# A change to a kernel

A Trainium2 kernel in Tile. Each change is traced through the code before it is run; then its result is given, and at the end why.

## The inputs

From the reference program:

~~~python
D_MODEL = 1024
BATCH = 1
SEQ = 1024
DEPTH = 2
CHUNK = 64
Q_BLOCK = 128
N_A_LAYERS = DEPTH // 2
N_B_LAYERS = DEPTH - N_A_LAYERS
HEAD_DIM = 64
FOX_HEADS = D_MODEL // HEAD_DIM
DIFF_HEADS = D_MODEL // (2 * HEAD_DIM)
DIFF_V_DIM = 2 * HEAD_DIM
D_FF = 2816
CONV_WIDTH = 3
ROPE_THETA = 10000.0
LN_EPS = 1e-5
RMS_EPS = 1e-5
DN_ALPHA = (2 * DEPTH) ** 0.25
DN_BETA = (8 * DEPTH) ** -0.25
kernel_name = 'yoco_fox_diffattn_convffn_deepnorm'
_drawn_inputs = setup_inputs
def setup_inputs(seed: int = 0) -> dict:
    key = jax.random.key(seed)
    ks = jax.random.split(key, 20)
    d = D_MODEL
    f32 = jnp.float32
    nrm = lambda k, shape, sc: jax.random.normal(k, shape, f32) * sc
    return {
        'x': jax.random.normal(ks[0], (BATCH, SEQ, d), f32),
        'a_w_in': nrm(ks[1], (N_A_LAYERS, d, 3 * d + FOX_HEADS), d ** -0.5),
        'a_b_f': jax.random.uniform(ks[2], (N_A_LAYERS, FOX_HEADS), f32, 1.0, 6.0),
        'a_w_out': nrm(ks[3], (N_A_LAYERS, d, d), DN_BETA * d ** -0.5),
        'kv_w': nrm(ks[4], (d, 2 * DIFF_HEADS * HEAD_DIM + DIFF_HEADS * DIFF_V_DIM), d ** -0.5),
        'b_w_q': nrm(ks[5], (N_B_LAYERS, d, 2 * DIFF_HEADS * HEAD_DIM), d ** -0.5),
        'b_lambda': nrm(ks[6], (N_B_LAYERS, 4, HEAD_DIM), 0.1),
        'b_subln_g': 1.0 + nrm(ks[7], (N_B_LAYERS, DIFF_V_DIM), 0.02),
        'b_w_out': nrm(ks[8], (N_B_LAYERS, DIFF_HEADS * DIFF_V_DIM, d), DN_BETA * d ** -0.5),
        'ffn_w_in': nrm(ks[9], (DEPTH, d, 2 * D_FF), d ** -0.5),
        'ffn_conv_w': nrm(ks[10], (DEPTH, CONV_WIDTH, 2 * D_FF), CONV_WIDTH ** -0.5),
        'ffn_conv_b': nrm(ks[11], (DEPTH, 2 * D_FF), 0.02),
        'ffn_w_out': nrm(ks[12], (DEPTH, D_FF, d), DN_BETA * D_FF ** -0.5),
        'ln_attn_g': 1.0 + nrm(ks[13], (DEPTH, d), 0.02),
        'ln_attn_b': nrm(ks[14], (DEPTH, d), 0.02),
        'ln_ffn_g': 1.0 + nrm(ks[15], (DEPTH, d), 0.02),
        'ln_ffn_b': nrm(ks[16], (DEPTH, d), 0.02),
    }
def setup_inputs(seed=0):
    import zlib
    import numpy as np
    out = dict(_drawn_inputs(seed))
    spreads = {}
    factors = {'b_subln_g': 8.0, 'ffn_conv_b': 5.87}
    for name, (base, spread) in spreads.items():
        noise = np.random.default_rng([zlib.crc32(name.encode()), seed]).standard_normal(out[name].shape)
        drawn = base * np.exp(spread * noise) if base else spread * noise
        out[name] = __import__('jax').numpy.asarray(drawn.astype(out[name].dtype))
    for name, factor in factors.items():
        out[name] = (out[name] * factor).astype(out[name].dtype)
    return out
~~~

## The kernel

This version passes the check below. Parts that the changes do not touch are left out, as marked.

~~~python
import math
from contextlib import ExitStack
import numpy as np
import concourse.bass as bass
from concourse import mybir
from concourse.masks import make_identity
from concourse._compat import with_exitstack
F32 = mybir.dt.float32
F32R = mybir.dt.float32r
AF = mybir.ActivationFunctionType
ALU = mybir.AluOpType
AX = mybir.AxisListType
PSUM = bass.MemoryType.PSUM
DRAM = bass.MemoryType.DRAM
P = 128
S = 1024
D = 1024
KT = D // P
NT = S // P
HD = 64
NHA = 16
NHB = 8
FF = 2816
NH = FF // P
# ... lines 25 to 28 left out
class Weave:
    def __init__(self):
        self.clock = 0.0
        self.at = {}
    def run(self, *streams):
        live = [dict(gen=g, total=t, ahead=a, done=0.0, cond=None) for g, t, a in streams]
        while live:
            best, when = None, None
            for st in live:
                r = st["cond"]() if st["cond"] else 0.0
                if r is None:
                    continue
                r = max(r, self.clock)
                key = (r, st["done"] / st["total"] - st["ahead"])
                if best is None or key < when:
                    best, when = st, key
            self.clock = when[0]
            best["cond"] = None
            c = next(best["gen"], None)
            if c is None:
                live.remove(best)
            elif callable(c):
                best["cond"] = c
            else:
                self.clock += c
                best["done"] += c
    def after(self, key, lat=0.0):
        return lambda: None if key not in self.at else self.at[key] + lat
def plain(gen):
    for _ in gen:
        pass
# ... lines 60 to 66 left out
def trunk_kernel(ctx, tc, A):
# ... lines 68 to 71 left out
    def pools(*names, side=None):
        st = ExitStack()
        kw = {"side": side} if side else {}
        return st, [st.enter_context(tc.tile_pool(name=n, bufs=1, reuse_waits="tile", **kw)) for n in names]
    const = ctx.enter_context(tc.tile_pool(name="const", bufs=1))
    wpool = ctx.enter_context(tc.tile_pool(name="wpool", bufs=3))
    sm = ctx.enter_context(tc.tile_pool(name="sm", bufs=6))
    psum = ctx.enter_context(tc.tile_pool(name="psum", bufs=2, space=PSUM))
    dram = ctx.enter_context(tc.tile_pool(name="dram", bufs=1, space=DRAM))
    ident = const.tile([P, P], F32, name="ident")
    make_identity(nc, ident)
    ident_r = const.tile([P, P], F32R, name="ident_r")
    nc.vector.tensor_copy(ident_r, ident)
    mask_f = const.tile([P, P], F32, name="mask_f")
    mask_a = const.tile([P, P], F32R, name="mask_a")
# ... lines 87 to 90 left out
    mask_b = const.tile([P, 64], F32R, name="mask_b")
# ... lines 92 to 94 left out
    mhalf = const.tile([P, 1], F32, name="mhalf")
    nc.gpsimd.memset(mhalf, -0.5)
    qk_scale = const.tile([P, 1], F32, name="qk_scale")
    nc.vector.memset(qk_scale[0:HD], -0.125)
    nc.vector.memset(qk_scale[HD:P], 1.0)
    xh = [None, None]
    xl = [None, None]
    def new_x(pool):
        for s in range(2):
            xh[s] = pool.tile([P, KT, 512], F32R, name=f"xh{s}", tag=f"xh{s}")
            xl[s] = pool.tile([P, KT, 512], F32R, name=f"xl{s}", tag=f"xl{s}")
    def xcols(parts, k, t0, n):
        s, o = divmod(t0, 512)
        return parts[s][:, k, o:o + n]
    def round_to(eng, out, in_):
        if eng == "act":
            nc.scalar.copy(out, in_)
        elif eng == "dve":
# ... lines 113 to 118 left out
    def split_w(src, eng, n=1024, into=None):
        raw = wpool.tile([P, n], F32, name="raw", tag="raw", bufs=2)
        nc.sync.dma_start(out=raw, in_=src)
        if into is None:
            into = (wpool.tile([P, n], F32R, name="whi", tag="whi"), wpool.tile([P, n], F32R, name="wlo", tag="wlo"))
        round_to(eng[0], into[0], raw)
        sub(eng[1], into[1], raw, f32(into[0]))
        return into
    def mm3_steps(ps, pairs, every, cost):
        n = 3 * len(pairs)
        i = 0
        for lh, ll, rh, rl in pairs:
            for a, b in ((lh, rh), (lh, rl), (ll, rh)):
                nc.tensor.matmul(ps, a, b, start=(i == 0), stop=(i == n - 1))
                i += 1
                if i % every == 0:
                    yield every * cost
    def mm3(ps, pairs):
        plain(mm3_steps(ps, pairs, 3, 0.0))
    def x_half(w, s):
        return [(w[0][:, k * P:(k + 1) * P], w[1][:, k * P:(k + 1) * P], xh[s][:, k, :], xl[s][:, k, :])
                for k in range(KT)]
    def layer_norm(y, g_bc, b_bc):
        st = sm.tile([P, 2, 6], F32, name="st", tag="st", bufs=3)
        for h in range(2):
            nc.vector.bn_stats(st[:, h, :], y[:, h * 512:(h + 1) * 512])
        mv = sm.tile([P, 2], F32, name="mv", tag="mv", bufs=3)
        nc.vector.bn_aggr(mv, st.rearrange("p a b -> p (a b)"))
        rs = sm.tile([P, 1], F32, name="rs", tag="rs", bufs=3)
        nc.gpsimd.tensor_scalar(rs, mv[:, 1:2], 1.0, EPS, ALU.mult, ALU.add)
        nc.gpsimd.tensor_tensor(rs, rs, mhalf, ALU.pow)
        nm = sm.tile([P, 1], F32, name="nm", tag="nm", bufs=3)
        nc.gpsimd.tensor_scalar(nm, mv[:, 0:1], rs, -1.0, ALU.mult, ALU.mult)
        nc.scalar.activation(y, y, AF.Identity, bias=nm, scale=rs)
        nc.vector.tensor_tensor(y, y, g_bc, ALU.mult)
        nc.vector.tensor_tensor(y, y, b_bc, ALU.add)
    def x_from(y, t):
        s, o = divmod(t * P, 512)
        for g in range(2):
            ps = psum.tile([P, 4, P], F32, name="tps", tag="T")
            for k in range(4):
                nc.tensor.transpose(ps[:, k, :], y[:, (4 * g + k) * P:(4 * g + k + 1) * P], ident)
            hi = xh[s][:, 4 * g:4 * g + 4, o:o + P]
            lo = xl[s][:, 4 * g:4 * g + 4, o:o + P]
            nc.scalar.copy(hi, ps)
# ... lines 164 to 214 stand in the diff
                for s in range(2):
# ... lines 216 to 223 stand in the diff
                        mm3(us[half][:, s * 512:(s + 1) * 512], x_half(ws[half], s))
            ts = []
            for half in range(2):
                c = i + half * NH
                u = us[half]
                t = fp.tile([P, S], F32, name="t", tag="t", bufs=3)
                nc.scalar.activation(t, u, AF.Identity, bias=cb[:, c:c + 1], scale=cw[:, 2, c:c + 1])
                for j in (1, 2):
                    nc.vector.scalar_tensor_tensor(t[:, j:], u[:, :S - j], cw[:, 2 - j, c:c + 1], t[:, j:],
                                                   ALU.mult, ALU.add)
                ts.append(t)
            nc.scalar.activation(ts[0], ts[0], AF.Silu)
            nc.vector.tensor_tensor(ts[0], ts[0], ts[1], ALU.mult)
            hi = fp.tile([P, S], F32R, name="hh", tag="hh", bufs=4)
            lo = fp.tile([P, S], F32R, name="hl", tag="hl", bufs=4)
            round_to("act", hi, ts[0])
            sub("gps", lo, ts[0], f32(hi))
            return hi, lo
        def down(c, hs, first, wide):
            ws = []
            for n, i in enumerate(c):
                into = None if n >= 2 else (fp.tile([P, D], F32R, name="w2hi", tag="w2hi", bufs=2),
                                            fp.tile([P, D], F32R, name="w2lo", tag="w2lo", bufs=2))
                ws.append(split_w(A["w2"][layer, i], ("act", "gps"), into=into))
            for t in range(NT):
                tt = slice(t * P, (t + 1) * P)
                if wide:
                    ps = psum.tile([P, S], F32, name="dn", tag="S")
                for h in range(2):
                    cc = slice(h * 512, (h + 1) * 512)
                    o = ps[:, cc] if wide else psum.tile([P, 512], F32, name="dn", tag="D" if h else "T")
                    mm3(o, [(hs[n][0][:, tt], hs[n][1][:, tt], ws[n][0][:, cc], ws[n][1][:, cc])
                            for n in range(len(c))])
                    if first:
                        nc.vector.scalar_tensor_tensor(Y[t][:, cc], Y[t][:, cc], ALPHA, o, ALU.mult, ALU.add)
                    elif not wide:
                        nc.vector.tensor_tensor(Y[t][:, cc], Y[t][:, cc], o, ALU.add)
                if wide:
                    nc.vector.tensor_tensor(Y[t], Y[t], ps, ALU.add)
                yield t
        chunks = [(2 * i, 2 * i + 1) for i in range(NH // 2 - 2)] + [tuple(range(NH - 4, NH))]
        prev = None
        for n, c in enumerate(chunks):
            hs = [hidden(c[0])]
            if prev:
# ... lines 269 to 274 stand in the diff
            new_x(xp)
# ... lines 276 to 282 stand in the diff
    def fox(xp, pool, top):
        oT_d = dram.tile([KT, P, S], F32, name="oTd")
        q_d = [dram.tile([HD, 2, S], F32R, name=f"qd{h}") for h in range(NHA)]
        k_d = [dram.tile([HD, 2, S], F32R, name=f"kd{h}") for h in range(NHA)]
        v_d = [dram.tile([P, 4, NT, P], F32R, name=f"vd{g}") for g in range(NHA // 4)]
        c_d = dram.tile([NHA, S], F32, name="cd")
        PT = 5
        scratch = lambda shape, nm: pool.tile(shape, F32, name=nm, tag="pt", bufs=PT)
        def load_x(s, k):
            raw = scratch([P, 512], "xraw")
            nc.sync.dma_start(out=raw, in_=A["xT"][:, k, s * 512:(s + 1) * 512])
# ... lines 294 to 301 stand in the diff
            src = A["av0"] if g == 0 else A["av"]
            wv = []
            for c in range(0, KT, per):
                m = min(per, KT - c) * n
                i = c // per if g == 0 else 2 * (g - 1) + c // per
                wv.append(split_w(src[i, :, :m], ("gps", "gps"), m))
                if g == 0 and c == 0:
                    for k in range(3):
                        load_x(0, k)
            if g == 0:
                for s, k in [(0, k) for k in range(3, KT)] + [(1, k) for k in range(KT)]:
                    load_x(s, k)
                bc_row(bf_bc, A["b_f"])
            def prs(t, ks):
                out = []
                for k in ks:
                    w, o = wv[k // per], (k % per) * n
                    out.append((xcols(xh, k, t * P, P), xcols(xl, k, t * P, P), w[0][:, o:o + n], w[1][:, o:o + n]))
                return out
            first = []
            if g == 0:
                first = [psum.tile([P, 512], F32, name="vp", tag="D" if t < 2 else "T") for t in range(4)]
                for k in range(KT):
                    for t in range(4):
                        (lh, ll, rh, rl), = prs(t, [k])
                        for i, (a, b) in enumerate(((lh, rh), (lh, rl), (ll, rh))):
                            nc.tensor.matmul(first[t][:, :n], a, b, start=k == 0 and i == 0, stop=k == KT - 1 and i == 2)
            for t in range(NT):
                if first:
                    ps = first.pop(0)
                    yield 24 * 116
                else:
                    ps = psum.tile([P, 512], F32, name="vp", tag="D")
                    yield from mm3_steps(ps[:, :n], prs(t, range(KT)), 8, 116 if g == 0 else 109)
                if g == 0:
                    nc.vector.tensor_tensor(fz[:, t, :], ps[:, 256:n], bf_bc, ALU.add)
                vt = const.tile([P, 4, 2, HD], F32R, name="vt", tag="vt", bufs=2)
# ... lines 339 to 344 left out
        def gates():
            n = NT * NHA
            z = fz.rearrange("p t h -> p (t h)")
            na, u, e, r, l = (scratch([P, n], f"g{i}") for i in range(5))
            nc.vector.scalar_tensor_tensor(na, z, -1.0, z, ALU.mult, ALU.min)
            nc.scalar.activation(e, na, AF.Exp)
            nc.vector.tensor_scalar(u, e, 1.0, None, ALU.add)
            nc.scalar.activation(l, u, AF.Ln)
            nc.vector.tensor_scalar(na, u, -1.0, None, ALU.add)
            nc.vector.tensor_tensor(e, e, na, ALU.subtract)
            nc.vector.reciprocal(r, u)
            nc.vector.tensor_tensor(e, e, r, ALU.mult)
            nc.vector.tensor_tensor(l, l, e, ALU.add)
            nc.vector.tensor_scalar(z, z, 0.0, None, ALU.min)
            nc.vector.tensor_tensor(z, z, l, ALU.subtract)
            ps = psum.tile([P, S], F32, name="gps", tag="S")
            for t in range(NT):
                nc.tensor.transpose(ps[:NHA, t * P:(t + 1) * P], fz[:, t, :], ident)
            ls = scratch([NHA, S], "ls")
            nc.vector.tensor_copy(ls, ps[:NHA, :])
            one = scratch([NHA, S], "one")
            nc.vector.memset(one, 1.0)
            c = scratch([NHA, S], "c")
            nc.vector.tensor_tensor_scan(out=c, data0=one, data1=ls, initial=0.0, op0=ALU.mult, op1=ALU.add)
            nc.sync.dma_start(out=c_d, in_=c)
        def qk(h):
            w = split_w(A["aqk"][h], ("gps", "gps"))
            hl = top.tile([P, 2, S], F32R, name="hl", tag="hl")
            for s in range(2):
                cs = slice(s * 512, (s + 1) * 512)
                ps = psum.tile([P, 512], F32, name="pj", tag="D")
                yield from mm3_steps(ps, x_half(w, s), 6, 216)
                nc.scalar.mul(hl[:, 0, cs], ps, qk_scale)
                nc.vector.scalar_tensor_tensor(hl[:, 1, cs], ps, qk_scale, f32(hl[:, 0, cs]), ALU.mult, ALU.subtract)
                move(out=q_d[h][:, :, cs], in_=hl[0:HD, :, cs])
                move(out=k_d[h][:, :, cs], in_=hl[HD:P, :, cs])
                end = W.clock
                if s == 1:
# ... lines 383 to 388 stand in the diff
            kb = pool.tile([P, S], F32R, name="kb", tag="kb", bufs=2)
            move(out=q2, in_=q_d[h].rearrange("p l s -> (p l) s"))
            for n, kk in enumerate((ka, kb)):
                move(out=kk, in_=k_d[h][:, n:n + 1, :].broadcast_to([HD, 2, S]))
            vv = pool.tile([P, NT, P], F32R, name="vv", tag="vv", bufs=3)
            move(out=vv, in_=v_d[h // 4][:, h % 4, :, :])
            cbc = pool.tile([P, S], F32, name="cbc", tag="cb", bufs=2)
            bc_row(cbc, c_d[h])
            if h % 2 == 0:
                oTs[h // 2] = pool.tile([P, S], F32, name="oT", tag="oT", bufs=2)
            return q2, ka, kb, cbc, vv, oTs[h // 2]
        def scores(i, q2, ka, kb, cbc):
            w = (i + 1) * P
            ps = psum.tile([P, S], F32, name="sc", tag="S")
            for c0 in range(0, w, 512):
                n = min(512, w - c0)
                dg = c0 + n == w
                nc.tensor.matmul(ps[:, c0:c0 + n], q2[:, i * P:w], ka[:, c0:c0 + n], start=True, stop=False)
                nc.tensor.matmul(ps[:, c0:c0 + n], q2[:, i * P:w], kb[:, c0:c0 + n], start=False, stop=not dg)
                if dg:
                    nc.tensor.matmul(ps[:, w - P:w], ident_r, mask_a, start=False, stop=True)
            pt = scratch([P, S], "pt")
            mn = sm.tile([P, 1], F32, name="mn", tag="mn")
            nc.vector.tensor_tensor_reduce(out=pt[:, :w], in0=ps[:, :w], in1=cbc[:, :w], op0=ALU.add,
                                           op1=ALU.min, scale=1.0, scalar=3e38, accum_out=mn)
            rs = sm.tile([P, 1], F32, name="rsum", tag="rsum")
            nc.scalar.activation(pt[:, :w], pt[:, :w], AF.Exp, bias=mn, scale=-1.0, accum_out=rs)
            rr = sm.tile([P, 1], F32, name="rr", tag="rr")
            nc.vector.reciprocal(rr, rs)
            nc.gpsimd.tensor_scalar(pt[:, :w], pt[:, :w], rr, 1.0, ALU.mult, ALU.mult)
            return pt
        def value(h, j, pts, vv, oT):
            pv = psum.tile([P, 256], F32, name="pv", tag="D")
# ... lines 422 to 442 left out
            for g in range(j + 1):
                if g >= 2:
                    yield lambda: wait[0][2]
                    down(*wait.pop(0)[:2])
# ... lines 447 to 449 left out
                wait.append((g, ts, r))
            while wait:
                yield lambda: wait[0][2]
                down(*wait.pop(0)[:2])
# ... lines 454 to 459 left out
            if h == NHA - 1:
                nc.sync.dma_start(out=oT_d[h // 2, :, c], in_=oT[:, c])
            elif h % 2 == 1 and j == NT // 2 - 1:
                nc.sync.dma_start(out=oT_d[h // 2], in_=oT)
        heads = {}
        def score_stream():
            for h in range(NHA):
                if h == 0:
                    yield W.after(("qk", 0), 7000)
                    heads[0] = load(0)
                q2, ka, kb, cbc, vv, oT = heads[h]
                for i in range(NT):
                    if i == 4 and h + 1 < NHA:
                        yield W.after(("qk", h + 1), 2000)
                        heads[h + 1] = load(h + 1)
                    u = h * 4 + i // 2
                    n = h * NT + i
                    if i % 2 == 0 and u >= 2:
                        yield W.after(("val", u - 2))
                    if n >= 2:
                        yield W.after(("sfree", n - 2))
                    W.at["sm", u, i % 2] = (scores(i, q2, ka, kb, cbc), W.clock)
                    cost = 108 * (i + 1) + 107
                    W.at["sfree", n] = W.clock + cost + 400 + 160 * (i + 1)
                    W.at["smt", u, i % 2] = W.clock + cost + 1500 + 600 * (i + 1)
                    yield cost
        def value_stream():
            for u in range(NHA * 4):
                h, j = divmod(u, 4)
                for q in range(2):
                    yield W.after(("smt", u, q))
                pts = [W.at["sm", u, q][0] for q in range(2)]
                yield from value(h, j, pts, heads[h][4], heads[h][5])
                W.at["val", u] = W.clock
        def dense():
            yield from v_group(0)
            gates()
            yield from qk(0)
            for g in range(4):
                nxt = v_group(g + 1) if g < 3 else iter(())
                for h in range(4 * g + 1, min(4 * g + 5, NHA)):
                    yield from take(nxt, 8)
                    if h == 4 * g + 4:
# ... lines 503 to 523 stand in the diff
            wv[0] = [split_w(A["bv"][2 * p + n], ("gps", "gps") if p > 1 else ("act", "dve")) for n in range(2)]
        for t in tiles:
            ps = psum.tile([P, 256], F32, name="vp", tag="D")
            prs = []
            for k in range(KT):
                w, o = wv[0][k // 4], (k % 4) * 256
                prs.append((xcols(xh, k, t * P, P), xcols(xl, k, t * P, P), w[0][:, o:o + 256], w[1][:, o:o + 256]))
            yield from mm3_steps(ps, prs, 8, 109)
            vt = const.tile([P, 2, 2, P], F32R, name="vt", tag="vt", bufs=2)
            src = ps.rearrange("p (h d) -> p h d", h=2)
            nc.scalar.copy(vt[:, :, 0, :], src)
            nc.vector.tensor_tensor(vt[:, :, 1, :], src, f32(vt[:, :, 0, :]), ALU.subtract)
# ... lines 536 to 547 stand in the diff
        bc_row(lp, A["lam"])
        lr = const.tile([P, 2], F32, name="lr")
        lj = big.tile([P, HD], F32, name="lj", tag="pt", bufs=5)
        for m in range(2):
            nc.vector.tensor_tensor_reduce(out=lj, in0=lp[:, 2 * m * HD:(2 * m + 1) * HD],
                                           in1=lp[:, (2 * m + 1) * HD:(2 * m + 2) * HD], op0=ALU.mult, op1=ALU.add,
                                           scale=1.0, scalar=0.0, accum_out=lr[:, m:m + 1])
        nc.scalar.activation(lr, lr, AF.Exp)
        nlam = const.tile([P, 1], F32, name="nlam")
        nc.vector.tensor_tensor(nlam, lr[:, 1:2], lr[:, 0:1], ALU.subtract)
        nc.vector.tensor_scalar(nlam, nlam, -LAMBDA_INIT, None, ALU.add)
        gsub = const.tile([P, 1], F32, name="gsub")
        nc.sync.dma_start(out=gsub, in_=A["subln"])
        nc.vector.tensor_scalar(gsub, gsub, 1.0 - LAMBDA_INIT, None, ALU.mult)
        def b_qk(h):
# ... lines 563 to 570 stand in the diff
                    ps = psum.tile([P, 512], F32, name="pj", tag="D")
                    yield from mm3_steps(ps, x_half(w, s), 6, 216)
                    nc.scalar.mul(tr[0:HD, cs], ps[HD:P, :], c)
                    nc.scalar.mul(tr[HD:P, cs], ps[0:HD, :], c)
                    nc.vector.scalar_tensor_tensor(t[:, cs], ps, c, cosT[:, cs], ALU.mult, ALU.mult)
                    nc.gpsimd.tensor_tensor(tr[:, cs], tr[:, cs], sinT[:, cs], ALU.mult)
                    nc.vector.tensor_tensor(t[:, cs], t[:, cs], tr[:, cs], ALU.add)
                    nc.scalar.copy(hl[:, 0, cs], t[:, cs])
                    nc.vector.tensor_tensor(hl[:, 1, cs], t[:, cs], f32(hl[:, 0, cs]), ALU.subtract)
                    for b in range(2):
                        move(out=(q_d if is_q else k_d)[h][:, b, :, cs], in_=hl[b * HD:(b + 1) * HD, :, cs])
                    end = W.clock
                    if s == 1 and is_q:
                        W.at["qk", h] = end
                    yield lambda: end + 900
        def load(h):
            kas, kbs = [], []
            for m in range(2):
                ka = big.tile([P, S], F32R, name="ka", tag="ka", bufs=3)
                kb = big.tile([P, S], F32R, name="kb", tag="kb", bufs=3)
                rows = k_d[h][32 * m:32 * m + 32].rearrange("c b l s -> (c b) l s")
                for n, kk in enumerate((ka, kb)):
                    move(out=kk, in_=rows[:, n:n + 1, :].broadcast_to([HD, 2, S]))
                kas.append(ka)
                kbs.append(kb)
            vv = big.tile([P, NT, 2, P], F32R, name="vv", tag="vv", bufs=2)
            move(out=vv.rearrange("p t a d -> p t (a d)"), in_=v1_d[h // 2][:, h % 2, :, :])
            return kas, kbs, vv
        def load_q(h, i):
            q2s = []
            for m in range(2):
                q2 = big.tile([P, 256], F32R, name="q2", tag="q2", bufs=4)
                rows = q_d[h][32 * m:32 * m + 32].rearrange("c b l s -> (c b l) s")
                move(out=q2, in_=rows[:, i * P:i * P + 256])
                q2s.append(q2)
            return q2s
        def scores(i, q, ka, kb):
# ... lines 608 to 618 left out
            pt = big.tile([P, S], F32, name="pt", tag="pt", bufs=5)
# ... lines 620 to 629 left out
        def value(h, i, pt, vv):
            pv = psum.tile([P, 2, P], F32, name="pv", tag="D")
# ... lines 632 to 651 left out
            for g in range(0, nk, 4):
                ts, r = up(g)
                yield 109 * min(4, nk - g)
                wait.append((g, ts, r))
            while wait:
                yield lambda: wait[0][2]
                g, ts, _ = wait.pop(0)
# ... lines 659 to 672 left out
        def out_stream():
            for h in range(NHB):
                for i in range(NT):
                    yield W.after(("o", h, i))
                    tp = psum.tile([P, P], F32, name="otp", tag="T")
                    nc.tensor.transpose(tp, outs.pop((h, i)), ident)
                    ot = pool.tile([P, P], F32, name="ot", tag="ot", bufs=2)
                    nc.scalar.mul(ot, tp, gsub)
                    nc.sync.dma_start(out=oT_d[h, :, i * P:(i + 1) * P], in_=ot)
                    W.at["out", h, i] = W.clock
                    yield 109
        outs, heads = {}, {}
        def score_stream():
            for h in range(NHB):
                if h == 0:
                    yield W.after(("qk", 0), 7000)
# ... lines 689 to 691 left out
                for i in range(NT):
                    if i == 4 and h + 1 < NHB:
                        yield W.after(("qk", h + 1), 2000)
                        heads[h + 1] = load(h + 1)
                    n = h * NT + i
                    if i % 2 == 0 and n + 2 < NHB * NT:
                        heads[(n + 2) // NT, (i + 2) % NT] = load_q((n + 2) // NT, (i + 2) % NT)
                    if n >= 2:
                        yield W.after(("val", n - 2))
                    got = []
                    for m in range(2):
                        if n:
                            yield W.after(("sfree", n - 1, m))
                        q = heads[h, i - i % 2][m][:, (i % 2) * P:(i % 2 + 1) * P]
                        got.append(scores(i, q, kas[m], kbs[m]))
                        cost = 108 * (i + 1) + 60
                        W.at["sfree", n, m] = W.clock + cost + 600 + 300 * (i + 1)
                        yield cost
                    W.at["sm", n] = combine(i, *got)
                    W.at["smt", n] = W.clock + 1500 + 600 * (i + 1)
        def value_stream():
            for h in range(NHB):
                for i in range(NT):
                    n = h * NT + i
                    yield W.after(("smt", n))
                    if n >= 2:
                        yield W.after(("out", (n - 2) // NT, (n - 2) % NT))
                    yield from value(h, i, W.at["sm", n], heads[h][2])
                    W.at["val", n] = W.clock
        def dense():
            clock = lambda: W.clock
            yield from b_v(0, clock, range(6, NT))
            yield from b_qk(0)
            for p in range(NHB // 2):
                nxt = b_v(p + 1, clock) if p < NHB // 2 - 1 else iter(())
                for h in range(2 * p + 1, min(2 * p + 3, NHB)):
                    yield from take(nxt, 16)
                    if h == 2 * p + 2:
# ... lines 730 to 756 stand in the diff
        pend.append((y, t))
        if t:
            x_from(*pend.pop(0))
# ... lines 760 to 779 stand in the diff
        return w.reshape(k // P, P, m // n, n).transpose(2, 1, 0, 3).reshape(m // n, P, (k // P) * n)
    def vcols(w):
        return w.reshape(2, 4, P, -1, 256).transpose(3, 0, 2, 1, 4).reshape(-1, P, 1024)
    def pair(a, b):
        k = a.shape[0]
        return np.stack([a.reshape(k, -1, HD), b.reshape(k, -1, HD)], 2).reshape(k, -1)
    def halves(w):
        k = w.shape[0]
        return w.reshape(k, 2, NHB, 2, HD // 2).transpose(0, 2, 3, 1, 4).reshape(k, -1)
    aw, kv, bq = i["a_w_in"][0], i["kv_w"], i["b_w_q"][0]
    lg, lb, fg, fb = i["ln_attn_g"], i["ln_attn_b"], i["ln_ffn_g"], i["ln_ffn_b"]
    w0 = np.concatenate([aw[:, 2 * D:2 * D + 256], aw[:, 3 * D:]], 1).reshape(KT, P, -1)
    w0 = np.concatenate([w0, np.zeros_like(w0[:1])])
    av0 = w0.reshape(3, 3, P, -1).transpose(0, 2, 1, 3).reshape(3, P, -1)
    inv = (1.0 / (np.float32(10000.0) ** (np.arange(0, HD, 2, dtype=np.float32) / np.float32(HD)))).astype(np.float32)
    ang = np.arange(S, dtype=np.float32)[None, :] * inv[:, None]
    cos, sin = np.cos(ang), np.sin(ang)
    out = {
        "xT": i["x"][0].T.reshape(KT, P, S).transpose(1, 0, 2),
        "x": i["x"][0],
        "aqk": cols(pair(aw[:, 0:D], aw[:, D:2 * D]), P),
        "av0": av0,
        "av": vcols(aw[:, 2 * D + 256:3 * D]),
        "b_f": i["a_b_f"][0],
        "awo": i["a_w_out"][0].reshape(KT, P, D),
        "bk": cols(halves(kv[:, 0:1024]), P),
        "bq": cols(halves(bq), P),
        "bv": vcols(kv[:, 1024:2048]),
        "lam": i["b_lambda"][0].reshape(-1),
        "subln": i["b_subln_g"][0].reshape(P, 1),
        "bwo": i["b_w_out"][0].reshape(KT, P, D),
        "w1": np.stack([cols(i["ffn_w_in"][n], P) for n in range(2)]),
        "w2": i["ffn_w_out"].reshape(2, NH, P, D),
        "cw": i["ffn_conv_w"].reshape(2, 3, 2 * NH, P).transpose(0, 3, 1, 2),
        "cb": i["ffn_conv_b"].reshape(2, 2 * NH, P).transpose(0, 2, 1),
        "lnp": np.stack([lg[0], lb[0], fg[0], fb[0], lg[1], lb[1], fg[1], fb[1]]),
        "cosT": np.concatenate([cos, cos, cos, cos]),
        "sinT": np.concatenate([-sin, -sin, sin, sin]),
    }
    return {k: np.ascontiguousarray(v) for k, v in out.items()}
def kernel(**inputs):
    import concourse.bacc as _bacc
    import concourse.tile as _tile
    from concourse.bass_utils import run_bass_kernel_spmd as _run
# ... lines 824 to 828 left out
    aps["out"] = nc.dram_tensor("out_0_dram", (S, D), F32, kind="ExternalOutput").ap()
# ... lines 830 to 832 left out
    return r.results[0]["out_0_dram"].reshape(1, S, D)
~~~

## The check

Each version is built for the chip and then run in the instruction-level simulator with its race detector on. The run must end, and the outputs must be finite and agree with the reference within bounds. A version can fail by a data race, a semaphore race, a deadlock, NaN or inf, wrong values, a read of memory that it has not written, or a refusal by the build. The simulator fills memory that was never written with NaN and refuses most reads of bytes that still belong to an earlier tile. Tile gives a tile its slot at its first write; tiles of one tag take their slots in the order in which the code first writes them, while other ready work may be reordered; a deadlock over slots is found when the kernel is built.

## Change 1, to the kernel above

~~~diff
--- before.py
+++ after.py
@@ -164,51 +164,64 @@
             nc.vector.tensor_tensor(lo, ps, f32(hi), ALU.subtract)
     def bc_row(dst, src):
         nc.sync.dma_start(out=dst, in_=src.partition_broadcast(P))
-    def out_proj(W, xp, w_src, oT_d, parts, res, x_d, ready, yw, gb):
-        yield W.after("dense")
-        ws = []
-        for s in range(2):
-            hi = xp.tile([P, 4, D], F32R, name=f"wo_hi{s}", tag=f"xh{s}")
-            lo = xp.tile([P, 4, D], F32R, name=f"wo_lo{s}", tag=f"xl{s}")
-            for k in range(4):
-                split_w(w_src[4 * s + k], ("gps", "dve"), into=(hi[:, k, :], lo[:, k, :]))
-                ws.append((hi[:, k, :], lo[:, k, :]))
-        g_bc, b_bc = gb()
-        for t in range(NT):
-            yield ready(t)
+    class OutProj:
+        def __init__(self, xp, w_src, oT_d, parts, res, x_d, y, g_bc, b_bc, ln):
+            self.xp, self.w_src, self.oT_d, self.parts, self.res, self.x_d = xp, w_src, oT_d, parts, res, x_d
+            self.y, self.g_bc, self.b_bc, self.ln = y, g_bc, b_bc, ln
+        def start(self):
+            self.ws = []
+            for s in range(2):
+                hi = self.xp.tile([P, 4, D], F32R, name=f"wo_hi{s}", tag=f"xh{s}")
+                lo = self.xp.tile([P, 4, D], F32R, name=f"wo_lo{s}", tag=f"xl{s}")
+                for k in range(4):
+                    split_w(self.w_src[4 * s + k], ("gps", "dve"), into=(hi[:, k, :], lo[:, k, :]))
+                    self.ws.append((hi[:, k, :], lo[:, k, :]))
+            bc_row(self.g_bc, A["lnp"][self.ln])
+            bc_row(self.b_bc, A["lnp"][self.ln + 1])
+        def tile(self, t):
             oraw = wpool.tile([P, KT, P], F32, name="oraw", tag="raw", bufs=2)
-            src = oT_d[:, :, t * P:(t + 1) * P].rearrange("k p s -> p k s")
-            for k0, k1 in parts:
+            src = self.oT_d[:, :, t * P:(t + 1) * P].rearrange("k p s -> p k s")
+            for k0, k1 in self.parts:
                 nc.sync.dma_start(out=oraw[:, k0:k1, :], in_=src[:, k0:k1, :])
             oh = wpool.tile([P, KT, P], F32R, name="oh", tag="whi")
             ol = wpool.tile([P, KT, P], F32R, name="ol", tag="wlo")
             round_to("act", oh, oraw)
             sub("dve", ol, oraw, f32(oh))
-            y = yw(t)
-            nc.sync.dma_start(out=y, in_=res[t])
+            y = self.y[t % 2]
+            nc.sync.dma_start(out=y, in_=self.res[t])
             for h in range(2):
                 ps = psum.tile([P, 512], F32, name="op", tag="D")
                 c = slice(h * 512, (h + 1) * 512)
-                yield from mm3_steps(ps, [(oh[:, k, :], ol[:, k, :], ws[k][0][:, c], ws[k][1][:, c])
+                yield from mm3_steps(ps, [(oh[:, k, :], ol[:, k, :], self.ws[k][0][:, c], self.ws[k][1][:, c])
                                           for k in range(KT)], 6, 216)
                 nc.vector.scalar_tensor_tensor(y[:, c], y[:, c], ALPHA, ps, ALU.mult, ALU.add)
-            layer_norm(y, g_bc, b_bc)
-            nc.sync.dma_start(out=x_d[t], in_=y)
-    def ffn(layer, xp, yp, fp, x_src, tail):
-        cw = fp.tile([P, 3, 2 * NH], F32, name="cw")
-        cb = fp.tile([P, 2 * NH], F32, name="cb")
-        g_bc = yp.tile([P, D], F32, name="g_bc")
-        b_bc = yp.tile([P, D], F32, name="b_bc")
-        order = range(NT) if layer == 0 else range(NT - 1, -1, -1)
-        Y = {t: yp.tile([P, D], F32, name=f"y{t}") for t in order}
+            layer_norm(y, self.g_bc, self.b_bc)
+            nc.sync.dma_start(out=self.x_d[t], in_=y)
+        def stream(self, W, ready):
+            yield W.after("dense")
+            self.start()
+            for t in range(NT - 2):
+                yield ready(t)
+                yield from self.tile(t)
+    def ffn(layer, op, xp, y_lo, rest, tail):
+        Y = {t: y_lo[0].tile([P, D], F32, name=f"y{t}") for t in range(y_lo[1])}
         new_x(xp)
-        for t in range(NT):
-            nc.sync.dma_start(out=Y[t], in_=x_src[t])
-        nc.sync.dma_start(out=cw, in_=A["cw"][layer])
-        nc.sync.dma_start(out=cb, in_=A["cb"][layer])
+        for t in range(y_lo[1]):
+            nc.sync.dma_start(out=Y[t], in_=op.x_d[t])
+        plain(op.tile(NT - 2))
         for t in range(4):
             x_from(Y[t], t)
+        plain(op.tile(NT - 1))
+        x_from(Y[4], 4)
+        fp = yp = cw = cb = None
+        def late_y():
+            for t in range(5, NT):
+                if t in Y:
+                    x_from(Y[t], t)
+                elif t >= NT - 2:
+                    x_from(op.y[t % 2], t)
         def hidden(i):
+            nonlocal fp, yp, cw, cb
             ws = [split_w(A["w1"][layer, i + half * NH], ("act", "dve")) for half in range(2)]
             us = [psum.tile([P, S], F32, name="u", tag="S") for half in range(2)]
             if i == 0:
@@ -216,8 +229,15 @@
                     for half in range(2):
                         mm3(us[half][:, s * 512:(s + 1) * 512], x_half(ws[half], s))
                     if s == 0:
-                        for t in range(4, NT):
-                            x_from(Y[t], t)
+                        late_y()
+                        fp, yp = rest()
+                        cw = fp.tile([P, 3, 2 * NH], F32, name="cw")
+                        cb = fp.tile([P, 2 * NH], F32, name="cb")
+                        nc.sync.dma_start(out=cw, in_=A["cw"][layer])
+                        nc.sync.dma_start(out=cb, in_=A["cb"][layer])
+                        for t in range(y_lo[1], NT):
+                            Y[t] = yp.tile([P, D], F32, name=f"y{t}")
+                            nc.sync.dma_start(out=Y[t], in_=op.x_d[t])
             else:
                 for half in range(2):
                     for s in range(2):
@@ -269,6 +289,8 @@
                 plain(down(*prev, False))
             hs += [hidden(i) for i in c[1:]]
             prev = (c, hs, n == 0)
+        g_bc = yp.tile([P, D], F32, name="g_bc")
+        b_bc = yp.tile([P, D], F32, name="b_bc")
         bc_row(g_bc, A["lnp"][4 * layer + 2])
         bc_row(b_bc, A["lnp"][4 * layer + 3])
         if layer == 0:
@@ -276,7 +298,6 @@
         for t in down(*prev, True):
             layer_norm(Y[t], g_bc, b_bc)
             tail(t, Y[t])
-        return Y
     x1_d = [dram.tile([P, D], F32, name=f"x1d{t}") for t in range(NT)]
     x2_d = [dram.tile([P, D], F32, name=f"x2d{t}") for t in range(NT)]
     x3_d = [dram.tile([P, D], F32, name=f"x3d{t}") for t in range(NT)]
@@ -294,8 +315,8 @@
             round_to("act", xh[s][:, k, :], raw)
             sub("dve", xl[s][:, k, :], raw, f32(xh[s][:, k, :]))
         new_x(xp)
-        bf_bc = const.tile([P, NHA], F32, name="bf_bc")
-        fz = const.tile([P, NT, NHA], F32, name="fz")
+        bf_bc = pool.tile([P, NHA], F32, name="bf_bc")
+        fz = pool.tile([P, NT, NHA], F32, name="fz")
         def v_group(g):
             n = 256 + (NHA if g == 0 else 0)
             per = 3 if g == 0 else 4
@@ -383,6 +404,7 @@
                     W.at["qk", h] = end
                 yield lambda: end + 1400
         oTs = {}
+        W = Weave()
         def load(h):
             q2 = pool.tile([P, S], F32R, name="q2", tag="q2", bufs=2)
             ka = pool.tile([P, S], F32R, name="ka", tag="ka", bufs=2)
@@ -503,21 +525,13 @@
                         yield from nxt
                     yield from qk(h)
             W.at["dense"] = W.clock
-        def gb():
-            g_bc = top.tile([P, D], F32, name="g_bc")
-            b_bc = top.tile([P, D], F32, name="b_bc")
-            bc_row(g_bc, A["lnp"][0])
-            bc_row(b_bc, A["lnp"][1])
-            return g_bc, b_bc
-        W = Weave()
-        hl2 = []
-        def yw(t):
-            if not hl2:
-                hl2.append(top.tile([P, 2, D], F32, name="yw", tag="hl"))
-            return hl2[0][:, t % 2, :]
+        y = top.tile([P, 2, D], F32, name="yw", tag="hl")
+        op = OutProj(xp, A["awo"], oT_d, ((0, KT - 1), (KT - 1, KT)), [A["x"][t * P:(t + 1) * P, :] for t in range(NT)],
+                     x1_d, [y[:, 0, :], y[:, 1, :]], top.tile([P, D], F32, name="g_bc"),
+                     top.tile([P, D], F32, name="b_bc"), 0)
         W.run((dense(), 250000.0, 0.12), (score_stream(), 16 * 4750.0, 0.0), (value_stream(), 16 * 8700.0, 0.0),
-              (out_proj(W, xp, A["awo"], oT_d, ((0, KT - 1), (KT - 1, KT)), [A["x"][t * P:(t + 1) * P, :] for t in range(NT)], x1_d,
-                        lambda t: W.after(("val", 60 + t // 2), 6000), yw, gb), 83000.0, -2.0))
+              (op.stream(W, lambda t: W.after(("val", 60 + t // 2), 6000)), 83000.0, -2.0))
+        return op
     v1_d = [dram.tile([P, 2, NT, 2 * P], F32R, name=f"b_v{p}") for p in range(NHB // 2)]
     def b_v(p, clock, tiles=range(NT), wv=[None]):
         if tiles[0] == 0:
@@ -536,12 +550,12 @@
             move(out=v1_d[p][:, :, t, :], in_=vt.rearrange("p h a d -> p h (a d)"))
             end = clock()
             yield lambda end=end: end + 1000
-    def diff(xp, pool, big):
+    def diff(xp, pool, big, keep):
         oT_d = dram.tile([KT, P, S], F32, name="oT2d")
         q_d = [dram.tile([HD, 2, 2, S], F32R, name=f"b_qd{h}") for h in range(NHB)]
         k_d = [dram.tile([HD, 2, 2, S], F32R, name=f"b_kd{h}") for h in range(NHB)]
-        cosT = pool.tile([P, S], F32, name="cosT", tag="cosT")
-        sinT = pool.tile([P, S], F32, name="sinT", tag="sinT")
+        cosT = keep.tile([P, S], F32, name="cosT", tag="cosT")
+        sinT = keep.tile([P, S], F32, name="sinT", tag="sinT")
         nc.sync.dma_start(out=cosT, in_=A["cosT"])
         nc.sync.dma_start(out=sinT, in_=A["sinT"])
         lp = big.tile([P, 4 * HD], F32, name="lp", tag="pt", bufs=5)
@@ -563,8 +577,8 @@
             for src, is_q in ((A["bk"], False), (A["bq"], True)):
                 w = split_w(src[h], ("act", "dve") if h == 0 else ("gps", "gps"))
                 c = -0.125 if is_q else 1.0
-                t = pool.tile([P, S], F32, name="rt", tag="rt")
-                tr = pool.tile([P, S], F32, name="rr_", tag="rr_")
+                t = keep.tile([P, S], F32, name="rt", tag="rt")
+                tr = keep.tile([P, S], F32, name="rr_", tag="rr_")
                 hl = pool.tile([P, 2, S], F32R, name="hl", tag="hl")
                 for s in range(2):
                     cs = slice(s * 512, (s + 1) * 512)
@@ -730,27 +744,30 @@
                         yield from nxt
                     yield from b_qk(h)
             W.at["dense"] = W.clock
-        def gb():
-            g_bc = pool.tile([P, D], F32, name="g_bc", tag="cosT")
-            b_bc = pool.tile([P, D], F32, name="b_bc", tag="sinT")
-            bc_row(g_bc, A["lnp"][4])
-            bc_row(b_bc, A["lnp"][5])
-            return g_bc, b_bc
         W = Weave()
-        yt = [pool.tile([P, D], F32, name="yw", tag=n) for n in ("rt", "rr_")]
-        yw = lambda t: yt[t % 2]
+        op = OutProj(xp, A["bwo"], oT_d, ((0, KT),), x2_d, x3_d, [], None, None, 4)
+        def finish():
+            op.y = [keep.tile([P, D], F32, name="yw", tag=n) for n in ("rt", "rr_")]
+            op.g_bc = keep.tile([P, D], F32, name="g_bc", tag="cosT")
+            op.b_bc = keep.tile([P, D], F32, name="b_bc", tag="sinT")
+            yield from op.stream(W, lambda t: W.after(("out", NHB - 1, t), 5000))
         W.run((dense(), 250000.0, 0.12), (score_stream(), 8 * 9300.0, 0.0), (value_stream(), 8 * 11700.0, 0.0),
-              (out_stream(), 64 * 109.0, 0.0),
-              (out_proj(W, xp, A["bwo"], oT_d, ((0, KT),), x2_d, x3_d, lambda t: W.after(("out", NHB - 1, t), 5000), yw, gb),
-               83000.0, -2.0))
-    st_x, (xp,) = pools("x_a", side="right")
-    st_a, (pool, top) = pools("att_a", "att_a2")
-    fox(xp, pool, top)
+              (out_stream(), 64 * 109.0, 0.0), (finish(), 83000.0, -2.0))
+        return op
+    st_xa, (xp,) = pools("x_a", side="right")
+    st_top, (top,) = pools("att_a2", side="right")
+    st_a, (pool,) = pools("att_a")
+    op = fox(xp, pool, top)
     st_a.close()
-    st_x.close()
-    st_f, (fp,) = pools("ffn_a", side="right")
-    st_x, (xp,) = pools("x_b")
-    st_y, (yp,) = pools("y_a")
+    st_xb, (xp,) = pools("x_b")
+    st_y, (y_lo,) = pools("y_a")
+    open_f = []
+    def rest_a():
+        st_top.close()
+        st_xa.close()
+        st, ps = pools("ffn_a", "y_a2", side="right")
+        open_f.append(st)
+        return ps
     pend = []
     def tail_a(t, y):
         nc.sync.dma_start(out=x2_d[t], in_=y)
@@ -760,20 +777,27 @@
         if t == NT - 1:
             plain(b_v(0, lambda: 0.0, range(0, 6)))
             x_from(*pend.pop(0))
-    ffn(0, xp, yp, fp, x1_d, tail_a)
+    ffn(0, op, xp, (y_lo, 6), rest_a, tail_a)
+    open_f.pop().close()
     st_y.close()
-    st_f.close()
+    st_k, (keep,) = pools("b_keep")
+    st_l, (pool,) = pools("att_b2")
     st_r, (big,) = pools("att_b1", side="right")
-    st_l, (pool,) = pools("att_b2")
-    diff(xp, pool, big)
+    op = diff(xp, pool, big, keep)
     st_l.close()
     st_r.close()
-    st_x.close()
-    st_r, (xp,) = pools("x_c", side="right")
-    st_l, (fp, yp) = pools("ffn_b", "y_b")
-    ffn(1, xp, yp, fp, x3_d, lambda t, y: nc.sync.dma_start(out=A["out"][t * P:(t + 1) * P, :], in_=y))
-    st_l.close()
-    st_r.close()
+    st_xc, (xp,) = pools("x_c", side="right")
+    st_y, (y_lo,) = pools("y_b", side="right")
+    def rest_b():
+        st_k.close()
+        st_xb.close()
+        st, ps = pools("ffn_b", "y_b2")
+        open_f.append(st)
+        return ps
+    ffn(1, op, xp, (y_lo, 6), rest_b, lambda t, y: nc.sync.dma_start(out=A["out"][t * P:(t + 1) * P, :], in_=y))
+    open_f.pop().close()
+    st_y.close()
+    st_xc.close()
 def _layout(i):
     def cols(w, n):
         k, m = w.shape
~~~

### Trace

1. Hunks in order.
 - `out_proj` becomes class `OutProj`. `start` writes `wo_hi`/`wo_lo` (tags `xh0..xl1`) and the broadcast rows. `tile(t)` uses `raw`, `whi`, `wlo` and PSUM `D`. `stream` covers only t = 0..5.
 - `ffn` takes `op`, `y_lo` and `rest`. Y[0..5] come from the first pool, tiles 6 and 7 are projected inside `ffn`, and `fp`, `yp`, `cw`, `cb`, Y[6], Y[7] appear inside `hidden(0)`.
 - `g_bc`/`b_bc` of `ffn` are made after the chunk loop. `return Y` goes.
 - `bf_bc` and `fz` move from `const` to `pool`. `W = Weave()` moves up in `fox`.
 - `fox` builds `op` with a `top` tile of tag `hl`. `diff` takes `keep` for `cosT`, `sinT`, `rt`, `rr_`, and `finish()` fills `op`.
 - The pool stack at the end is reordered with sides.

2. New names. `start` and `tile` use `split_w`, `A`, `psum`, `wpool`, `nc`, `mm3_steps`: all are locals of `trunk_kernel`, visible from methods of a nested class. Inside `hidden`, `nonlocal fp, yp, cw, cb` binds the names set by `fp = yp = cw = cb = None`. `down` reads the same `fp`. `rest()` returns the two-element list from `pools`, which unpacks into `fp, yp`. In `fox`, `qk` reads `W.clock` only when run, after `W = Weave()`.

3. Which output tiles are projected, and when? Stream trips are t = 0 to 5, among them t = 0 (y slot 0), t = 3 (slot 1) and t = 5 (slot 1). Then `plain(op.tile(NT - 2))` does t = 6 in `y[0]` and `plain(op.tile(NT - 1))` does t = 7 in `y[1]`. Each writes `self.x_d[t]`. The initial loads read `op.x_d[0..5]`, all emitted by the stream, since `W.run` loops until every stream is gone. `ready(6)` and `ready(7)` are no longer awaited, but they only shaped emission order. `value(15, 3)` and its `oT_d` DMA are emitted before `W.run` returns, and in `diff` `out_stream` has likewise finished. The DRAM dependency is tracked by tile.

4. Do columns 512..1023 of x receive every tile? `x_from(Y[0..3])` fills `xh[0]`; `x_from(Y[4], 4)` starts `xh[1]`. In `late_y`, t = 5 is in Y; 6 and 7 are not, so `x_from(op.y[0], 6)` and `x_from(op.y[1], 7)` run. At that time `op.y[0]` holds normalized tile 6, because tile 7 went to the other half. Only afterwards does `for t in range(y_lo[1], NT)` add Y[6], Y[7]. The s = 1 matmuls come after `late_y`. This holds for both layers.

5. Are the projection weights overwritten by `new_x(xp)`? In layer 0 `xp` is now `x_b`, while `self.ws` lives in `x_a`, closed only in `rest_a`. In layer 1 the new x is in `x_c` and the weights in `x_b`, closed in `rest_b`. Both closings come after `op.tile(7)` and after `late_y`, the last reads of `op.y`. `self.oT_d` is DRAM; nothing in `tile` touches `att_a` or `att_b`.

6. Early `tile()` calls. In `fox`, `y` of tag `hl` is named before the sixteen `hl` tiles of `qk`. A slot is given at first write, which is the residual DMA in `tile(0)`, after `W.after("dense")`. In `diff`, `finish()` runs its head while dense still works, so the `g_bc` with `tag="cosT"` is named while `cosT` is still to be read. Its first write is `bc_row(self.g_bc, ...)` in `start`, emitted after `W.at["dense"]`, hence after the last `b_qk` read. `op.y` with tags `rt`/`rr_` behaves the same. `op.y` is empty only until that head has run, and `tile` needs it later.

7. Pool order. Left: base, `att_a`; right: `x_a`, `att_a2`. `att_a` closes, then `x_b`, `y_a` open left. `rest_a` closes `att_a2`, then `x_a`, last opened first, and opens `ffn_a`, `y_a2` right. After `ffn`, those close, then `y_a`, the left top. Then `b_keep`, `att_b2` left and `att_b1` right. Both att pools close, and `x_c`, `y_b` open right. `rest_b` closes `b_keep`, then `x_b`: the left order is right. The last closings are left, then `y_b`, `x_c`. No pool closes out of order.

8. Space at the new peak, the start of `ffn`. `x_b` is 4 × 16384 = 65536, Y[0..5] 24576, `x_a` 65536, `top` 8192 + 4096 + 4096 = 16384. Sum 172032. In layer 1, `keep` is 4 × 4096 = 16384, the same sum. `wpool` is 2 × 4096 + 6 × 4096 = 32768, giving 204800. The Trainium skill's SBUF page leaves 224 − 16 = about 208 KiB, so `const` plus `sm` may take about 8,000.

9. `const`: `ident`, `ident_r`, `mask_f`, `mask_a` 2048; `mask_b` 256; `mhalf`, `qk_scale` 64; `vt` 2 × 2048 = 4096; `lr`, `nlam`, `gsub` 96. That is 6560. `sm`, with 32-byte rounding: `st` 192, `mv`, `rs`, `nm` 288, `mn`, `rsum`, `rr` 576, so 1056. Total 7616, which leaves about 400. Left-out lines may add small `sm` tags at 192 each; two would still fit. Those lines are not printed, so this fits on what is visible, by a thin margin. Moving `bf_bc` (64) and `fz` (512) out of `const` is exactly what makes the room.

10. Other peaks. `fox`: base about 40 KiB, x 64, `top` 16, printed `pool` tiles 72 plus 0.6: about 193, and the growth there is nil. `ffn` body: 40 + 64 + 24 on the left, 60.7 + 16 on the right, about 204.7 KiB, no larger than before. The left side never meets the right.

11. Could slots deadlock? In `hidden(0)` two `whi`/`wlo` pairs and both `S` tiles are held while `late_y` runs. `late_y` needs only PSUM `T`, whose readers write `xh[1]` and `xl[1]`. `op.tile` needs `raw`, `whi`, `wlo` and `D`, all of them before `split_w` of `hidden(0)`. The `cw`, `cb`, Y[6], Y[7] DMAs wait for readers of `x_a` and `top`, namely tile 7's matmuls and `late_y`. None of these needs a later sync DMA, so no cycle closes. PSUM stays at `S` 4 banks, `D` 2, `T` 2.

12. First write of `fz`: `v_group(0)` writes all eight t before `gates` reads it, inside `att_a`, which is open throughout `fox`. `cw` and `cb` are loaded before the first activation of `hidden(0)`, and Y[6], Y[7] before the first `down`. The final `g_bc`, `b_bc` come from `yp` after it is bound, with `bc_row` next. In layer 0 `new_x(xp)` follows, over `x_b`, and `b_v` and `diff` keep using it while `x_b` stays open.

13. Weighing. No ordering or value fault was found. The riskiest access is `x_from(op.y[t % 2], t)` on tiles in pools about to be freed, closed by `late_y()` standing before `fp, yp = rest()`. The leftover doubt is the space sum in step 9, where unseen small tags have about 400 bytes of room; a refusal there would come first. The forecast is a pass.

Verdict before the run: it passes the check (chance of passing: 77 in 100).

### Result

The version passed the check.

## Why change 1 passed

A near version read memory that it had not written, or went out of bounds:

~~~text
RuntimeError: Attempt to read data for sbuf tensor xh1_18640 (id: 2911) accessed memory that's potentially conflicting with
  - kb_17326 (line 604, id: 2646)
~~~

From that version to this one:

~~~diff
--- before.py
+++ after.py
@@ -795,5 +795,5 @@
         open_f.append(st)
         return ps
-    ffn(1, op, xp, (y_lo, 5), rest_b, lambda t, y: nc.sync.dma_start(out=A["out"][t * P:(t + 1) * P, :], in_=y))
+    ffn(1, op, xp, (y_lo, 6), rest_b, lambda t, y: nc.sync.dma_start(out=A["out"][t * P:(t + 1) * P, :], in_=y))
     open_f.pop().close()
     st_y.close()
~~~

The fragile place is the coverage of token tiles 0 to 7 by `x_from` at the start of `ffn`. Tiles 0 to 4 are transposed directly. The rest go through `late_y`, which has two branches: `if t in Y` and `elif t >= NT - 2`. With `(y_lo, 6)`, Y holds 0 to 5, so tile 5 takes the first branch and tiles 6 and 7 come from `op.y[0]` and `op.y[1]`. All four blocks of `xh[1]` and `xl[1]` are then written before the s = 1 matmuls.

The near version passes `(y_lo, 5)` for layer 1. Y holds 0 to 4, and 5 is below NT - 2 = 6, so neither branch takes tile 5 and nothing is raised. Y[5] is later loaded by the `range(y_lo[1], NT)` loop, but never transposed. Columns 128 to 255 of each k row of `xh[1]` stay unwritten.

The message fits: it names a read of `xh1` that meets bytes of `kb`, a tile of the closed `att_b1` pool, which opened on the same right side as `x_c`. It does not name the columns; the code gives them. The deciding rule is the code's own: the count must be at least NT - 2. The checker's refusal of an earlier tile's bytes exposes a breach.

On a chip. No chip run of this version is shown, and a pass in the simulator leaves that open.

The trace in hindsight. The forecast was right. Step 4 decided it: it walked t = 5, 6 and 7 through `late_y` and found tile 5 in Y, which is the place the near version breaks.

Step 13 ranked pool closing as the riskiest access; the near run points to the coverage in step 4. The space doubt of step 9 rested on left-out lines; the result settles that the build finds room. The result also bears out the slot argument of step 11 and the early `tile()` calls of step 6.

To carry over. When a loop fills a buffer through an `if`/`elif` with no `else`, and one bound comes from a parameter, walk every index between the two bounds and check that each block is written before the first whole-buffer read.
